# A change to a kernel

A Trainium2 kernel in Tile. Each change is traced through the code before it is run; then its result is given, and at the end why.

## The inputs

From the reference program:

~~~python
D_MODEL = 1024
BATCH = 1
SEQ = 512
DEPTH = 2
DEC_BATCH = 8
DEC_SEQ = 1
PAST_LEN = 2048
PAGE_SIZE = 128
N_A_LAYERS = DEPTH // 2
N_B_LAYERS = DEPTH - N_A_LAYERS
POOL_WINDOWS = (2, 4, 8, 16)
N_POOL_GROUPS = len(POOL_WINDOWS)
POOL_GROUP = D_MODEL // N_POOL_GROUPS
POOL_BUF = max(POOL_WINDOWS) - 1
HEAD_DIM = 64
N_HEADS = D_MODEL // HEAD_DIM
N_KV_HEADS = 4
GROUP = N_HEADS // N_KV_HEADS
KV_DIM = N_KV_HEADS * HEAD_DIM
WINDOW = 128
BLOCK = WINDOW
ROT_DIM = HEAD_DIM // 4
ROPE_THETA = 500000.0
D_FF = 2816
EPS = 1e-5
kernel_name = 'yoco_pool_swa_sink_macaron_step'
_drawn_inputs = setup_inputs
def setup_inputs(seed: int = 0) -> dict:
    key = jax.random.key(seed)
    ks = jax.random.split(key, 20)
    f32 = jnp.float32
    wb = min(WINDOW, PAST_LEN)
    nrm = lambda k, s, sc: jax.random.normal(k, s, f32) * sc
    return {
        'x_prompt': nrm(ks[0], (BATCH, SEQ, D_MODEL), 1.0),
        'x_sample': nrm(ks[1], (DEC_BATCH, DEC_SEQ, D_MODEL), 1.0),
        'state_pool': nrm(ks[2], (N_A_LAYERS, DEC_BATCH, POOL_BUF, D_MODEL), 1.0),
        'cache_k_win': nrm(ks[3], (DEC_BATCH, wb, N_KV_HEADS, HEAD_DIM), 1.0),
        'cache_v_win': nrm(ks[4], (DEC_BATCH, wb, N_KV_HEADS, HEAD_DIM), 1.0),
        'norm_g': 1.0 + nrm(ks[5], (DEPTH, 3, D_MODEL), 0.05),
        'ffn_w_gate': nrm(ks[6], (DEPTH, 2, D_MODEL, D_FF), D_MODEL ** -0.5),
        'ffn_w_up': nrm(ks[7], (DEPTH, 2, D_MODEL, D_FF), D_MODEL ** -0.5),
        'ffn_w_down': nrm(ks[8], (DEPTH, 2, D_FF, D_MODEL), D_FF ** -0.5),
        'pool_w': nrm(ks[9], (N_A_LAYERS, N_POOL_GROUPS, POOL_GROUP, POOL_GROUP), POOL_GROUP ** -0.5),
        'pool_scale': 1.0 + nrm(ks[10], (N_A_LAYERS, D_MODEL), 0.1),
        'kv_norm_g': 1.0 + nrm(ks[11], (D_MODEL,), 0.05),
        'w_kv': nrm(ks[12], (D_MODEL, 2 * KV_DIM), D_MODEL ** -0.5),
        'w_q': nrm(ks[13], (N_B_LAYERS, D_MODEL, N_HEADS * HEAD_DIM), D_MODEL ** -0.5),
        'w_o': nrm(ks[14], (N_B_LAYERS, N_HEADS * HEAD_DIM, D_MODEL), (N_HEADS * HEAD_DIM) ** -0.5),
        'attn_sinks': nrm(ks[15], (N_B_LAYERS, N_HEADS), 0.5),
        'final_norm_g': 1.0 + nrm(ks[16], (D_MODEL,), 0.05),
    }
def setup_inputs(seed=0):
    import zlib
    import numpy as np
    out = dict(_drawn_inputs(seed))
    spreads = {}
    factors = {'attn_sinks': 8.0}
    for name, (base, spread) in spreads.items():
        noise = np.random.default_rng([zlib.crc32(name.encode()), seed]).standard_normal(out[name].shape)
        drawn = base * np.exp(spread * noise) if base else spread * noise
        out[name] = __import__('jax').numpy.asarray(drawn.astype(out[name].dtype))
    for name, factor in factors.items():
        out[name] = (out[name] * factor).astype(out[name].dtype)
    return out
~~~

## The kernel

This version passes the check below. Parts that the changes do not touch are left out, as marked.

~~~python
import math
from contextlib import ExitStack
import numpy as np
import concourse.bass as bass
import concourse.tile as tile
from concourse import mybir
from concourse.masks import make_identity
from concourse._compat import with_exitstack
F32 = mybir.dt.float32
F32R = mybir.dt.float32r
I32 = mybir.dt.int32
AF = mybir.ActivationFunctionType
ALU = mybir.AluOpType
AX = mybir.AxisListType
P = 128
D = 1024
KT = 8
FF = 2816
SP = 512
NS = 8
TOK = SP + NS
TW = TOK + NS
H = TOK // 2
PARTS = (8, 8, 6)
LAG = 2
VLAG = 3
NH = 3
CUT = (slice(0, 384), slice(384, 520))
NPL = (4, 3, 2, 3)
HD = 64
NB = SP // P
WINS = (2, 4, 8, 16)
EPS = 1e-5
PAST = 2048
NEG = -1.0e30
C_MASK = 0
C_COS = C_MASK + 512
C_SIN = C_COS + TOK
C_SEL = C_SIN + TOK
C_AB = C_SEL + 32
C_CG = C_AB + 2
C_SG = C_CG + TOK
C_END = C_SG + TOK
B_G = 0
B_S = 512
B_T = 520
B_W = 776
# ... lines 48 to 88 left out
def rows(raw):
    return raw.rearrange("p k c -> p (k c)").rearrange("p (r k c) -> p r k c", r=2, k=KT)
class Weights:
    def __init__(self, nc, rawp, splp, chunks_ahead, ahead):
        self.nc, self.rawp, self.splp = nc, rawp, splp
        self.ca, self.ahead = chunks_ahead, ahead
        self.chunks, self.items = [], []
        self.nl = self.na = self.ns = self.ng = 0
        self.late = None
        self.stop = 10**9
        self.pin = lambda ins: ins
    def chunk(self, *dmas):
        self.chunks.append([list(dmas), None, None])
        return len(self.chunks) - 1
    def piece(self, ch, view):
        self.items.append([ch, view, None])
    def last(self):
        if self.late is not None:
            self.piece(*self.late)
            self.late = None
    def load(self, i):
        while self.nl <= min(i, len(self.chunks) - 1):
            self.begin(len(self.chunks[self.nl][0]))
            self.nl += 1
    def begin(self, n):
        c = self.chunks[self.nl]
        if c[1] is None:
            c[1] = self.rawp.tile([P, KT, 256], F32, tag="raw", name=f"raw{self.nl}")
        for f in c[0][:n]:
            f(c[1])
        c[0] = c[0][n:]
    def add_up(self, i):
        while self.na <= min(i, len(self.chunks) - 1):
            c = self.chunks[self.na]
            if c[2]:
                c[2](c[1])
            self.na += 1
    def sums(self, ch, again):
        G, V, tmp = self.nc.gpsimd, self.nc.vector, {}
        def blk(raw, r, c):
            return rows(raw)[:, r - 1, 4 * c - 4 : 4 * c, :]
        def loaded(raw):
            s1 = self.splp.tile([P, 4, P], F32, tag="S", name="S", bufs=4)
            tmp[1] = s1
            again(s1)
            G.dma_start(s1, blk(raw, 2, 2), accum_op=ALU.add)
            G.dma_start(blk(raw, 2, 1), blk(raw, 1, 1), accum_op=ALU.add)
        self.chunks[ch][2] = loaded
        def s2(raw):
            V.tensor_tensor(blk(raw, 1, 1), blk(raw, 1, 1), tmp[1], op=ALU.add)
            return blk(raw, 1, 1)
        def s4(raw):
            V.tensor_tensor(blk(raw, 1, 2), blk(raw, 1, 2), blk(raw, 1, 1), op=ALU.add)
            return blk(raw, 1, 2)
# ... lines 143 to 150 left out
    def _split(self, i):
        nc = self.nc
        while self.ns <= min(i, len(self.items) - 1):
# ... lines 154 to 158 left out
            wh = self.splp.tile([P, 4, P], F32R, tag="wh", name="wh")
            wl = self.splp.tile([P, 4, P], F32R, tag="wl", name="wl")
# ... lines 161 to 170 left out
            self.ns += 1
    def get(self):
        self._split(self.ng)
        w = self.items[self.ng][2]
        self.ng += 1
        return w
    def prefetch(self):
        self._split(min(self.ng - 1 + self.ahead, self.stop))
@with_exitstack
def yoco_step(ctx, tc, ins, outs):
# ... lines 181 to 184 left out
    V, S, T = nc.vector, nc.scalar, nc.tensor
    cp = ctx.enter_context(tc.tile_pool(name="cp", bufs=1))
    big = ctx.enter_context(tc.tile_pool(name="big", bufs=8))
    rawp = ctx.enter_context(tc.tile_pool(name="rawp", bufs=3))
    splp = ctx.enter_context(tc.tile_pool(name="splp", bufs=6))
    psp = ctx.enter_context(tc.tile_pool(name="psp", bufs=4, space=bass.MemoryType.PSUM))
    cnt = [0]
    def duo():
        cnt[0] += 1
        return psp.tile([P, 2, 512], F32, tag="ps", name=f"ps{cnt[0]}")
    def ps():
        return duo()[:, 0, :]
    def pair(tags, shape, dtype=F32R):
        return tuple(big.tile(shape, dtype, tag=t, name=t) for t in tags)
    XX, TT, HH = ("xh", "xl"), ("th", "tl"), ("hh", "hl")
    def later(ins):
        return tc.keep_in_program_order(ins)
    ordered = [False]
    def seq(ins):
        return later(ins) if ordered[0] else ins
    def split(dst, src, scale=None):
        hi, lo = dst
        if scale is None:
            seq(S.activation(hi, src, AF.Copy))
            seq(V.tensor_tensor(lo, src, hi.bitcast(F32), op=ALU.subtract))
        else:
            seq(S.activation(hi, src, AF.Copy, scale=scale))
            seq(V.scalar_tensor_tensor(lo, src, scale, hi.bitcast(F32), op0=ALU.mult, op1=ALU.subtract))
    ordered = [False]
    def seq(ins):
        return later(ins) if ordered[0] else ins
    def split(dst, src, scale=None):
        hi, lo = dst
        if scale is None:
            S.activation(hi, src, AF.Copy)
            V.tensor_tensor(lo, src, hi.bitcast(F32), op=ALU.subtract)
        else:
            S.activation(hi, src, AF.Copy, scale=scale)
            V.scalar_tensor_tensor(lo, src, scale, hi.bitcast(F32), op0=ALU.mult, op1=ALU.subtract)
    def later(ins):
        return tc.keep_in_program_order(ins)
    W = Weights(nc, rawp, splp, 2, 5)
    def ld(dst, src):
        return lambda raw: later(nc.sync.dma_start(dst(raw), src))
    def plain(ch, kt, col):
        n = (kt + 1) // 2
        for k0, k1 in ((0, n), (n, kt)):
            W.piece(ch, lambda raw, k0=k0, k1=k1: raw[:, k0:k1, col : col + P])
            W.last()
# ... lines 234 to 303 left out
    ident = cp.tile([P, P], F32, name="ident")
    make_identity(nc, ident)
    ones = cp.tile([P, P], F32, name="ones")
    V.memset(ones, 1.0)
    eps = cp.tile([P, 1], F32, name="eps")
    nc.gpsimd.memset(eps, EPS)
    acc = cp.tile([P, TW], F32, name="acc")
    V.memset(acc[:, TOK:], 0.0)
    x = [cp.tile([P, TOK], F32, name=f"x{k}") for k in range(KT)]
    gT = cp.tile([P, 72], F32, name="gT")
    def gcol(n, k):
        return gT[:, n * 8 + k : n * 8 + k + 1]
    N_KV, N_FIN, N_PS = 6, 7, 8
    r_tok = cp.tile([P, 8], F32, name="r_tok")
    R = cp.tile([P, TOK], F32, name="R")
    def hcols(t, hf):
        return t[:, hf * H : (hf + 1) * H]
    def halves(t):
        return t.rearrange("p (h c) -> p h c", h=2)
    def square(k, pool, tag, order=lambda ins: ins):
        sq = pool.tile([P, TOK], F32, tag=tag, name="sq", bufs=1 if tag == "rp0" else 2)
        order(S.activation(sq, x[k], AF.Square))
        if k == 0:
            order(V.tensor_copy(acc[:, :TOK], sq))
        else:
            order(V.tensor_tensor(acc[:, :TOK], acc[:, :TOK], sq, op=ALU.add))
    pss_ = [None]
    nsb = [4]
    def rstd_tok():
# ... lines 333 to 337 left out
        v, y, t_ = (cp.tile([P, 5], F32, tag=n, name=n) for n in ("nv", "ny", "nt"))
# ... lines 339 to 346 left out
    def rstd_samples():
        pr2 = pss_[0][:, 0, 8 : 8 + NS]
        seq(T.matmul(pr2, r_tok[:, 4:5].broadcast_to([P, P]), ident[:, 112:120], start=True, stop=True))
        seq(S.copy(R[:, SP:], pr2))
    def rstd_all():
        pr, pr2 = pss_[0][:, 1, :], pss_[0][:, 0, 8 : 8 + NS]
        for t in range(4):
            T.matmul(
                pr[:, t * P : (t + 1) * P], r_tok[:, t : t + 1].broadcast_to([P, P]), ident, start=True, stop=True
            )
        T.matmul(pr2, r_tok[:, 4:5].broadcast_to([P, P]), ident[:, 112:120], start=True, stop=True)
        S.copy(R[:, :SP], pr)
        S.copy(R[:, SP:], pr2)
    def terms(w, xx):
        return ((w[0], xx[0]), (w[0], xx[1]), (w[1], xx[0]))
    def mm(w, kk, mov, banks, first, last, halves=(0, 1), pin=seq):
        for i, (a, b) in enumerate(terms(w, mov)):
            for hf in halves:
                ins = T.matmul(
                    banks[:, hf, :H],
                    a[:, kk, :],
                    hcols(b, hf),
                    start=(first and i == 0),
                    stop=(last and i == 2),
                )
                pin(ins)
    def mm_tile(mov, banks, prefetch=True):
        nk = len(mov)
        n = (nk + 1) // 2
        for k0, k1 in ((0, n), (n, nk)):
            w = W.get()
            if prefetch:
                W.prefetch()
            for k in range(k0, k1):
                mm(w, k - k0, mov[k], banks, k == 0, k == nk - 1)
    def product(mov, bank, more=False):
        w = W.get()
        W.prefetch()
        for kk in range(4):
# ... lines 386 to 394 left out
    def hidden(g, hs):
        hp = pair(hs.tags, [P, TOK])
        split(hp, g)
        hs.append(hp)
    class Hidden(list):
        def __init__(self, tags):
            self.tags = tags
    copied, there = [], [False]
    def known():
        there[0] = True
        while copied:
            copied.pop(0)()
    def plain_tile(tmp, mov, hs, hooks):
        pg, pu = duo(), duo()
        for k0 in (0, 4):
            for banks in (pg, pu):
                w = W.get()
                W.prefetch()
                for k in range(k0, k0 + 4):
                    mm(w, k - k0, mov[k], banks, k == 0, k == KT - 1)
                if hooks:
                    hooks.pop(0)()
        plain_end(tmp, pg, pu, hs)
    def plain_end(tmp, pg, pu, hs):
        g = tmp.tile([P, TOK], F32, tag="g", name="g")
        t = tmp.tile([P, TOK], F32, tag="t", name="t")
        if not there[0]:
            S.copy(halves(g), pg[:, :, :H])
            S.copy(halves(t), pu[:, :, :H])
            def rest():
                V.tensor_tensor(g, g, R, op=ALU.mult)
                S.activation(g, g, AF.Silu)
                V.scalar_tensor_tensor(g, t, -1.0, g, op0=ALU.mult, op1=ALU.mult)
                hidden(g, hs)
            copied.append(rest)
        else:
            V.tensor_tensor(halves(g), pg[:, :, :H], halves(R), op=ALU.mult)
# ... lines 432 to 435 left out
    def finish():
        if unfinished:
            unfinished.pop()()
    def strassen_tile(tmp, xx, tt, hs):
        B = lambda src, ks, hf: [tuple(hcols(z, hf) for z in src[k]) for k in ks]
        lo, up = range(4), range(4, 8)
        g = tmp.tile([P, TOK], F32, tag="g", name="g")
        t = tmp.tile([P, TOK], F32, tag="t", name="t")
        sa = tmp.tile([P, TOK], F32, tag="sa", name="sa")
        sb = tmp.tile([P, H], F32, tag="sb", name="sb", bufs=nsb[0])
# ... lines 446 to 460 left out
        def rest():
            V.tensor_tensor(hcols(g, 1), sb, hcols(t, 1), op=ALU.mult)
            product(B(tt, up, 1), a, True)
            V.tensor_tensor(hcols(g, 0), a[:, :H], hcols(t, 0), op=ALU.mult)
            hidden(g, hs)
        unfinished.append(rest)
    def sums(tmp, n, tt):
        for k in range(4):
            xa = tmp.tile([P, TOK], F32, tag="sa", name="xa")
            xb = tmp.tile([P, TOK], F32, tag="sa", name="xb")
            for kk, xn in ((k, xa), (k + 4, xb)):
                S.activation(xn, x[kk], AF.Copy, scale=gcol(n, kk))
            t12 = tmp.tile([P, TOK], F32, tag="sb", name="t12", bufs=nsb[0])
            t34 = tmp.tile([P, TOK], F32, tag="sb", name="t34", bufs=nsb[0])
# ... lines 475 to 486 left out
    def ffn(fi, tmp, mov, hooks, tt, tags, after, before_last=None, first=None, by_parts=None, hold=False):
        j = 0
        for pi, n in enumerate(PARTS):
# ... lines 490 to 504 left out
            def add(m, bank, hfs):
                c = slice(hfs[0] * H, (hfs[-1] + 1) * H)
                u = tmp.tile([P, TOK], F32, tag="sb", name="u", bufs=nsb[0])[:, c]
                parts = lambda z: z.rearrange("p (h c) -> p h c", c=H)
                pin = later if last and hold and m == KT - 1 else seq
                pin(V.tensor_tensor(parts(u), bank[:, hfs[0] : hfs[-1] + 1, :H], parts(R[:, c]), op=ALU.mult))
                pin(V.scalar_tensor_tensor(x[m][:, c], u, -0.5, x[m][:, c], op0=ALU.mult, op1=ALU.add))
# ... lines 512 to 515 left out
            for m in (0, 1):
                for k0, k1 in ((0, nk), (nk, n)):
                    w = W.get()
                    for k in range(k0, min(k1, n - 1)):
                        mm(w, k - k0, hs[k], banks[m], k == 0, False)
                    finish()
                late.append((w, m))
            for w, m in late:
                mm(w, n - 1 - nk, hs[n - 1], banks[m], False, True)
# ... lines 525 to 539 left out
            for i in range(2 * rest):
                m, c = KT - rest + i % rest, CUT[i // rest]
                if i < rest:
                    ws[m] = W.get(), W.get()
                bank = ps()[:, : c.stop - c.start]
                for k in range(n):
# ... lines 546 to 551 left out
                def add_part():
                    u = tmp.tile([P, TOK], F32, tag="sb", name="u", bufs=nsb[0])[:, : c.stop - c.start]
                    seq(V.tensor_tensor(u, bank, R[:, c], op=ALU.mult))
                    seq(V.scalar_tensor_tensor(x[m][:, c], u, -0.5, x[m][:, c], op0=ALU.mult, op1=ALU.add))
                by_parts(m, i // rest, add_part)
    def ff_pool():
        return tc.tile_pool(name="ff", bufs=2)
    def deferred(n, tmp, tag, tags, lst, w=TOK, hold=False):
        def f(k):
            z = pair(tags, [P, w])
            if hold and k == KT - 1:
                square(k, tmp, tag, later)
            split(tuple(a[:, :TOK] for a in z), x[k], gcol(n, k))
            lst.append(z)
            if not hold or k < KT - 1:
                square(k, tmp, tag)
        return f
    def start_hooks(tmp, n, tt, late):
        steps = sums(tmp, n, tt)
        step = lambda: next(steps, None)
        there[0] = False
        none = lambda: None
        def norm():
            rstd_tok()
            step()
        def norm_all():
            rstd_all()
            known()
        return [none] * late + [norm, none, norm_all] + [step] * 7
    mov1 = []
    with ff_pool() as tmp:
        xv = x_prompt[0].rearrange("(b p) c -> p b c", p=P)
        xt = {}
        def load_x(eng, c, b2):
            xt[c, b2] = big.tile([P, 2, 256], F32, tag=TT[b2], name="xt")
            later(eng.dma_start(xt[c, b2], xv[:, 2 * b2 : 2 * b2 + 2, c * 256 : (c + 1) * 256]))
        grow = tmp.tile([48, P], F32, tag="g", name="grow")
        grow2 = tmp.tile([24, P], F32, tag="g", name="grow2")
        later(nc.scalar.dma_start(grow, norm_g.rearrange("l n (k p) -> (l n k) p", p=P)))
        xs = [big.tile([NS, 512], F32, tag=t, name="xs") for t in HH]
# ... lines 592 to 596 left out
        warm = cp.tile([P, 1], F32, name="warm")
# ... lines 598 to 609 left out
        sinks = cp.tile([P, 64], F32, name="sinks")
        nsinks = cp.tile([P, 64], F32, name="nsinks")
        sink_s = cp.tile([P, 2], F32, name="sink_s")
        sraw = cp.tile([P, 16], F32, name="sraw")
# ... lines 614 to 619 left out
        def x_tile(k):
# ... lines 621 to 633 left out
            later(V.scalar_tensor_tensor(xl, x[k], gcol(0, k), xh.bitcast(F32), op0=ALU.mult, op1=ALU.subtract))
            mov0.append((xh, xl))
        W.pin = later
        first = duo(), duo()
        x_tile(0)
        ws = [W.get()]
        x_tile(1)
        ws.append(W.get())
        for k in range(KT):
            if k == 3:
                ws = [ws[0], ws[1], W.get(), W.get()]
            for o, banks in enumerate(first):
                mm(ws[k // 4 * 2 + o], k % 4, mov0[k], banks, k == 0, k == KT - 1, pin=later)
# ... lines 647 to 657 left out
        sel = cp.tile([P, 34], F32, name="sel")
        sts = cp.tile([P, KT, NS], F32, name="sts")
        def pool_prep():
            wp3 = pool_w[0].rearrange("g (k p) c -> p (g k) c", p=P)
            def raw(shape, src):
                r = splp.tile(shape, F32, tag="S", name="pr", bufs=4)
                nc.scalar.dma_start(r, src)
                return r
# ... lines 666 to 679 left out
            for i in range(4):
                raws.append(raw([P, 2, 256], wp3[:, 2 * i : 2 * i + 2, :]))
            for i in range(4):
                prep["w", i] = pair(TT, [P, 2, 256])
                split(prep["w", i], raws[i])
                raws.append(raw([P, 512], bands[:, i, :512]))
                yield
            for i in range(4):
                G = big.tile([P, B_T], F32R, tag="th", name="G")
                S.activation(G[:, :512], raws[4 + i], AF.Copy)
                prep["G", i] = G
                raws.append(raw([P, B_W - 512], bands[:, i, 512:]))
            yield
            for i in range(4):
                S.activation(prep["G", i][:, 512:], raws[8 + i][:, : B_T - 512], AF.Copy)
                bt = big.tile([P, 2, 256], F32R, tag="tl", name="bt")
# ... lines 696 to 699 left out
        after = deferred(1, tmp, "g", XX, mov1, TW, True)
        ffn(0, tmp, mov0, start_hooks(tmp, 0, tt, 2), tt, HH, after, pool_prep(), first, hold=True)
    with tc.tile_pool(name="pm", bufs=2) as pm:
# ... lines 703 to 705 left out
        r5 = pm.tile([P, 1], F32, name="r5", bufs=1)
        def zt(gi):
# ... lines 708 to 711 left out
            for tau in range(5):
                o = banks[tau // 2][:, (tau % 2) * 256 : (tau % 2) * 256 + 256]
                views.append(o)
                n = 0
                for kk in range(2):
# ... lines 717 to 722 left out
        def zt_evac(views):
            zh = pm.tile([P, 5, 256], F32R, tag="zh", name="zh")
            zl = pm.tile([P, 5, 256], F32R, tag="zl", name="zl")
            for tau in range(5):
                split((zh[:, tau, :], zl[:, tau, :]), views[tau], r_tok[:, tau : tau + 1] if tau < 4 else r5)
            return zh, zl
        def band(gi, zz):
            zh, zl = zz
            Gt, (th, tl) = prep["G", gi], (prep["T", gi][:, 0, :], prep["T", gi][:, 1, :])
            G = lambda c: Gt[:, B_G + c : B_G + c + 256]
            for mi in range(2):
# ... lines 734 to 758 left out
                split(z, x[m], gcol(2, m))
                mov2.append(z)
        mov2 = []
        hx = pm.tile([P, KT, P], F32, name="hx", bufs=1)
# ... lines 763 to 783 left out
        for a in range(2):
# ... lines 785 to 787 left out
            hrow = splp.tile([120, 512], F32, tag="S", name="hrow", bufs=4)
# ... lines 789 to 807 left out
    kvp = kvs.enter_context(tc.tile_pool(name="kvp", bufs=1))
    kT2 = kvp.tile([P, 2, TOK], F32, tag="kT", name="kT")
    kT = [kT2[:, g, :] for g in range(2)]
    vtok = kvp.tile([P, NB, 256], F32, name="vtok")
    knew = kvp.tile([NS, 256], F32, name="knew")
    vnew = kvp.tile([NS, 256], F32, name="vnew")
    swap = [i + 8 if i < 8 else i - 8 if i < 16 else i for i in range(32)]
    def rope(out, banks, cosr, sinr, pool, tags):
        n = 1 if tags[0] == "rp0" else 2
        raw = pool.tile([P, TOK], F32, tag=tags[0], name="rp0", bufs=n)
        sw = pool.tile([P, TOK], F32, tag=tags[1], name="rp1", bufs=n)
        S.copy(halves(raw), banks[:, :, :H])
        V.tensor_tensor(out, raw, cosr, op=ALU.mult)
        V.stream_shuffle(sw, raw, swap)
        V.tensor_tensor(sw, sw, sinr, op=ALU.mult)
        V.tensor_tensor(out, out, sw, op=ALU.add)
    mov4 = []
    nsb[0] = 3
    with ff_pool() as tmp:
# ... lines 827 to 833 left out
        cs = rawp.tile([P, 2, TOK], F32, tag="raw", name="cs")
        nc.scalar.dma_start(cs.rearrange("p a t -> p (a t)"), consts[:, C_COS : C_COS + 2 * TOK])
        def kv_pass(after):
            banks = [duo() for _ in range(2)]
            for k0 in (0, 4):
                ws = [W.get(), W.get()]
                W.prefetch()
                for k in range(k0, k0 + 4):
                    for w, bk in zip(ws, banks):
                        mm(w, k - k0, movk[k], bk, k == 0, k == KT - 1)
                    after(k)
            return banks
        def during_k(k):
            if k == 1:
                rstd_tok()
            if k == 3:
                rstd_all()
        mov3, tt = [], {}
        steps = sums(tmp, 3, tt)
        def during_v(k):
            mov3.append(pair(HH, [P, TOK]))
            split(mov3[k], x[k], gcol(3, k))
            if k >= 4:
                next(steps)
# ... lines 858 to 863 left out
        vT = [tmp.tile([P, TOK], F32, tag="g", name="vT") for g in range(2)]
        for g in range(2):
            V.tensor_tensor(halves(vT[g]), vb[g][:, :, :H], halves(R), op=ALU.mult)
        def outputs():
            win = tmp.tile([P, 256], F32, tag="t", name="win")
# ... lines 869 to 890 left out
        def attention_prep():
            for i in range(4):
                kc.append(splp.tile([P, 2, 256], F32, tag="S", name="kc", bufs=4))
# ... lines 894 to 896 left out
            for i in range(4):
                z = pair(("tl", "tl"), [P, SP])
                if i < 2:
                    kk.append(z)
                    split(z, kT[i][:, :SP])
                else:
                    vv.append(tuple(a.rearrange("p (b c) -> p b c", b=2) for a in z))
                    split(vv[-1], vtok[:, 2 * i - 4 : 2 * i - 2, :])
                if i:
                    yield
            for i in range(4):
                pk = ps()
                for j in range(4):
                    T.transpose(pk[:, j * P : (j + 1) * P], kc[i][:, j // 2, (j % 2) * P : (j % 2 + 1) * P], ident)
                S.copy(kc[i].rearrange("p b c -> p (b c)"), pk)
                yield
        step = lambda: next(steps, None)
        hooks = [step, outputs] + [step] * 4
        ffn(2, tmp, mov3, hooks, tt, XX, deferred(4, tmp, "g", HH, mov4), attention_prep())
    nsb[0] = 4
    mov5, mov6 = [], []
    with tc.tile_pool(name="at", bufs=2) as at:
        cst = at.tile([P, 512], F32, name="cst", bufs=1)
        nc.scalar.dma_start(cst, consts[:, C_MASK : C_MASK + 512])
        csq = at.tile([64, 2, TOK], F32, name="csq", bufs=1)
        nc.scalar.dma_start(csq.rearrange("p a t -> p (a t)"), consts[:64, C_CG : C_CG + 2 * TOK])
        cosq, sinq = csq[:, 0, :], csq[:, 1, :]
        qz = [at.tile([P, 2, 4, NS], F32, name=f"qz{g}", bufs=1) for g in range(2)]
        for g in range(2):
            nc.gpsimd.memset(qz[g], 0.0)
        nr8 = at.tile([P, NB], F32, name="nr8", bufs=1)
        oS = at.tile([P, KT, NS], F32, name="oS", bufs=1)
        oT, qraw = [], {}
        def q_half(banks, k0):
            w = W.get()
            W.prefetch()
            for k in range(k0, k0 + 4):
                mm(w, k - k0, mov4[k], banks, k == 0, k == KT - 1)
        swap16 = [i + 8 if i % 16 < 8 else i - 8 for i in range(32)]
        turned = {}
        def strips(z):
            return [z[e * 64 : e * 64 + 16, :] for e in range(2)]
        def q_evac(t, banks):
            qraw[t] = big.tile([P, TOK], F32, tag="th", name="qraw")
            later(S.copy(halves(qraw[t]), banks[:, :, :H]))
            if t % 2 == 0:
                turned[t // 2] = at.tile([64, TOK], F32, tag="qT", name="qG", bufs=1)
            for e, rows in enumerate(strips(qraw[t])):
                o = t % 2 * 32 + e * 16
                nc.sync.dma_start(turned[t // 2][o : o + 16, :], rows)
        def q_turn(s):
            G = turned[s]
            sw = at.tile([64, TOK], F32, tag="rp0", name="rp1", bufs=1)
            seq(V.stream_shuffle(sw, G, swap16))
            seq(V.tensor_tensor(G, G, cosq[:64], op=ALU.mult))
            seq(V.tensor_tensor(sw, sw, sinq[:64], op=ALU.mult))
            seq(V.tensor_tensor(G, G, sw, op=ALU.add))
            for t in (2 * s, 2 * s + 1):
                for e, rows in enumerate(strips(qraw[t])):
                    o = t % 2 * 32 + e * 16
                    if e:
                        nc.gpsimd.dma_start(rows, G[o : o + 16, :])
                    else:
                        nc.sync.dma_start(rows, G[o : o + 16, :])
        def q_split(t):
            qq[t] = pair(XX, [P, SP])
            split(qq[t], qraw[t][:, :SP])
            for e in range(2):
                rows = slice(e * 64, e * 64 + 64)
                nc.gpsimd.tensor_copy(qz[t // 4][rows, e, t % 4, :], qraw[t][rows, SP:])
        class Unit:
            def __init__(self, t, h):
                self.t, self.h = t, h
                self.bs = (2 * h, 2 * h + 1)
            def scores(self):
                qh, ql = qq[self.t]
                kh, kl = kk[self.t // 4]
                pe = duo()
                self.pe = (pe[:, 0, :], pe[:, 1, :])
                for bi, b in enumerate(self.bs):
                    n = 256 if b else P
                    qc = slice(b * P, (b + 1) * P)
                    kc_ = slice(max(b - 1, 0) * P, max(b - 1, 0) * P + n)
                    for i, (q_, k_) in enumerate(((qh, kh), (ql, kh), (qh, kl))):
                        for e in range(2):
                            rows = slice(e * 64, e * 64 + 64)
                            o = self.pe[e][:, bi * 256 : bi * 256 + n]
                            seq(T.matmul(o, q_[rows, qc], k_[rows, kc_], start=(i == 0), stop=(i == 2)))
            def softmax(self):
                c0 = self.t * 8 + self.h * 4
                nm, self.den = (at.tile([P, 4], F32, tag=n, name=n) for n in ("nm", "den"))
                pool = at if (2 * self.t + self.h) % 3 < 2 else kvp
                sm = pool.tile([P, 2, TOK], F32, tag="sm" if pool is at else "kT", name="sm")
                sm = sm.rearrange("p b (e c) -> p (b e) c", e=2)
                seq(V.tensor_copy(sm[:, :, 256], nsinks[:, c0 : c0 + 4]))
                self.sms = []
                for i in range(4):
                    bi, e = i // 2, i % 2
                    b = self.bs[bi]
                    n = 256 if b else P
                    mk = C_MASK + 256 if b else C_MASK
                    self.sms.append(sm[:, i, 256 - n :])
                    seq(
                        V.tensor_tensor_reduce(
                            out=sm[:, i, 256 - n : 256],
                            in0=self.pe[e][:, bi * 256 : bi * 256 + n],
                            in1=cst[:, mk : mk + n],
                            op0=ALU.add,
                            op1=ALU.min,
                            scale=nr8[:, b : b + 1],
                            scalar=nsinks[:, c0 + i : c0 + i + 1],
                            accum_out=nm[:, i : i + 1],
                        )
                    )
                for i in range(4):
                    z = sm[:, i, 256 - (256 if self.bs[i // 2] else P) : 257]
                    seq(
                        S.activation(
                            z, z, AF.Exp, scale=-1.0, bias=nm[:, i : i + 1], accum_out=self.den[:, i : i + 1]
                        )
                    )
            def scale(self):
                den = self.den
                seq(V.reciprocal(den, den))
                for i in range(4):
                    p_ = self.sms[i][:, : 256 if self.bs[i // 2] else P]
                    seq(V.tensor_scalar(p_, p_, den[:, i : i + 1], None, op0=ALU.mult))
            def turn(self):
                self.pts = []
                both = duo()
                for bi, b in enumerate(self.bs):
                    for kt in (0,) if b == 0 else (0, 1):
                        for e in range(2):
                            seq(
                                T.transpose(
                                    both[:, bi, kt * 256 + e * P : kt * 256 + (e + 1) * P],
                                    self.sms[2 * bi + e][:, kt * P : (kt + 1) * P],
                                    ident,
                                )
                            )
                for bi, b in enumerate(self.bs):
                    n = 512 if b else 256
                    pp = pair(XX, [P, 512])
                    split(tuple(z[:, :n] for z in pp), both[:, bi, :n])
                    self.pts.append(pp)
            def values(self):
                gp = self.t // 4
                po = ps()
                for bi, b in enumerate(self.bs):
                    kts = (0,) if b == 0 else (0, 1)
                    pth, ptl = self.pts[bi]
                    n = 0
                    for kt in kts:
                        kb_ = max(b - 1, 0) + kt
                        kc_ = slice(kt * 256, kt * 256 + 256)
                        vs = slice(gp * P, (gp + 1) * P)
                        vh, vl = (z[:, kb_ % 2, vs] for z in vv[kb_ // 2])
                        for a, p_ in ((vh, pth), (vl, pth), (vh, ptl)):
                            seq(
                                T.matmul(
                                    po[:, bi * 256 : (bi + 1) * 256],
                                    a,
                                    p_[:, kc_],
                                    start=(n == 0),
                                    stop=(n == 3 * len(kts) - 1),
                                )
                            )
                            n += 1
                po3 = po.rearrange("p (b e q) -> p b e q", b=2, e=2)
                if self.h == 0:
                    oT.append(big.tile([P, SP], F32, tag="th", name="oT"))
                for e in range(2):
                    rows = slice(e * 64, e * 64 + 64)
                    dst = oT[self.t][rows, self.bs[0] * P : (self.bs[1] + 1) * P].rearrange("p (b q) -> p b q", b=2)
                    seq(S.copy(dst, po3[rows, :, e, :]))
        qb, qq = {}, {}
        def q_part(t, h):
            if h == 0:
                qb[t] = duo()
            q_half(qb[t], 4 * h)
        ordered[0], W.pin = True, later
        later(S.activation(warm, ones[:, 0:1], AF.Exp))
        for h in (0, 1):
            q_part(0, h)
        q_evac(0, qb[0])
        rstd_tok()
        q_part(1, 0)
        seq(V.tensor_scalar(nr8, r_tok[:, :NB], -0.125, None, op0=ALU.mult))
        q_part(1, 1)
        q_evac(1, qb[1])
        rstd_samples()
        rs8 = at.tile([P, NS], F32, name="rs8", bufs=1)
        seq(V.tensor_scalar(rs8, R[:, SP:], 0.125, None, op0=ALU.mult))
        q_part(2, 0)
        q_part(2, 1)
        q_turn(0)
        q_evac(2, qb[2])
        q_part(3, 0)
        q_split(0)
        q_split(1)
        q_parts = {n: (3 + (n + 1) // 2, (n + 1) % 2) for n in range(9)}
        q_evacs = {0: 3, 2: 4, 4: 5, 6: 6, 8: 7}
        q_turns = {1: 1, 5: 2, 9: 3}
        q_splits = {2: (2,), 3: (3,), 6: (4,), 7: (5,), 10: (6, 7)}
        prT = at.tile([P, P], F32, name="prT", bufs=1)
        sT = at.tile([P, P], F32, name="sT", bufs=1)
        sT4 = sT.rearrange("p (b g i) -> p g b i", b=NS, g=2)
        def sample_scores(g, b0):
            pk = ps()
            for b in range(b0, b0 + 4):
                c0 = (b - b0) * 8
                keys = kc[b // 2][:, b % 2, g * P : (g + 1) * P]
                seq(T.matmul(pk[:, c0 : c0 + 8], keys, qz[g][:, :, :, b], start=True, stop=True))
            seq(
                V.tensor_tensor(
                    sT4[:, g, b0 : b0 + 4, :],
                    pk[:, :32].rearrange("p (b i) -> p b i", b=4),
                    rs8[:, b0 : b0 + 4].unsqueeze(2).broadcast_to([P, 4, 8]),
                    op=ALU.mult,
                )
            )
        def sample_softmax():
            pd = ps()
            seq(T.transpose(pd[:, :P], sT, ident))
            smx = at.tile([P, 4], F32, name="smx", bufs=1)
            pr = at.tile([P, P], F32, name="pr", bufs=1)
            seq(V.tensor_reduce(smx[:, 0:1], pd[:, :P], axis=AX.X, op=ALU.max))
            seq(V.scalar_tensor_tensor(smx[:, 1:2], smx[:, 0:1], -1.0, sink_s[:, 1:2], op0=ALU.mult, op1=ALU.min))
            seq(S.activation(pr, pd[:, :P], AF.Exp, bias=smx[:, 1:2], accum_out=smx[:, 2:3]))
            seq(S.activation(smx[:, 3:4], sink_s[:, 0:1], AF.Exp, bias=smx[:, 1:2]))
            seq(V.tensor_tensor(smx[:, 2:3], smx[:, 2:3], smx[:, 3:4], op=ALU.add))
            seq(V.reciprocal(smx[:, 2:3], smx[:, 2:3]))
            seq(V.tensor_scalar(pr, pr, smx[:, 2:3], None, op0=ALU.mult))
            return pr
        def sample_turn(pr):
            pk = ps()
            seq(T.transpose(pk[:, :P], pr, ident))
            seq(V.tensor_copy(prT, pk[:, :P]))
        def sample_values(b0):
            pk = ps()
            for b in range(b0, b0 + 4):
                for g in range(2):
                    c0 = b * 16 + g * 8
                    o = pk[:, c0 - b0 * 16 : c0 - b0 * 16 + 8]
                    seq(T.matmul(o, vc[0][:, b, g * P : (g + 1) * P], prT[:, c0 : c0 + 8], start=True, stop=True))
            pO5 = pk[:, :64].rearrange("p (b t e i) -> p e t i b", b=4, t=2, e=2)
            for e in range(2):
                rows = slice(e * 64, e * 64 + 64)
                for g in range(2):
                    seq(V.tensor_copy(oS[rows, g * 4 : g * 4 + 4, b0 : b0 + 4], pO5[rows, e, g, :, :]))
        def o_split():
            t = len(mov5)
            z = pair(HH, [P, TOK])
            split(tuple(a[:, :SP] for a in z), oT[t])
            mov5.append(z)
        def o_samples(t):
            split(tuple(a[:, SP:TOK] for a in mov5[t]), oS[:, t, :])
        parts = {}
        def o_part(m, k0, halves_=(0, 1), after=None):
            if m not in parts:
                parts[m] = duo(), W.get()
            bank, w = parts[m]
            if len(parts) == 1:
                W.prefetch()
            for k in range(k0, k0 + 4):
                mm(w, k - k0, mov5[k], bank, k == k0, k == k0 + 3, halves_)
            if halves_[-1] == 1:
                seq(V.tensor_tensor(halves(x[m]), bank[:, :, :H], halves(x[m]), op=ALU.add))
                del parts[m]
                if after is not None:
                    after(m)
        pr_s, vc = [], []
        def load_values():
            vc.append(rawp.tile([P, NS, 256], F32, tag="raw", name="vc"))
            later(nc.sync.dma_start(vc[0], cache_v.rearrange("b s g d -> s b (g d)")))
            nc.gpsimd.dma_start(vc[0][0:1], vnew)
        jobs = {
            8: [lambda: sample_scores(0, 0)],
            9: [lambda: sample_scores(0, 4)],
            11: [lambda: sample_scores(1, 0), lambda: sample_scores(1, 4)],
            12: [lambda: pr_s.append(sample_softmax()), lambda: o_part(0, 0, (0,))],
            13: [lambda: sample_turn(pr_s[0]), lambda: o_part(1, 0, (0,))],
            14: [lambda: sample_values(0), lambda: sample_values(4)],
            15: [lambda: o_part(0, 0, (1,)), lambda: o_part(1, 0, (1,))],
            16: [lambda: o_part(2, 0), lambda: o_part(3, 0)],
            17: [lambda: o_part(4, 0), lambda: o_part(5, 0)],
            18: [lambda: o_part(6, 0), lambda: o_part(7, 0)],
        }
        o_splits = {9: (0,), 10: (1,), 11: (2, 3), 13: (4,), 15: (5,), 17: (6,), 18: (7,)}
        units = [Unit(n // 2, n % 2) for n in range(2 * KT)]
        for n in range(2 * KT + VLAG):
            if n < 2 * KT:
                units[n].scores()
                units[n].softmax()
            if 1 <= n <= 2 * KT:
                units[n - 1].scale()
            if n in q_parts:
                q_part(*q_parts[n])
            if LAG <= n < 2 * KT + LAG:
                units[n - LAG].turn()
            if n == 18:
                units[n - VLAG].values()
            for job in jobs.get(n, ()):
                job()
            if VLAG <= n < 18:
                units[n - VLAG].values()
            if n in q_evacs:
                q_evac(q_evacs[n], qb[q_evacs[n]])
            if n in q_turns:
                q_turn(q_turns[n])
            for t in q_splits.get(n, ()):
                q_split(t)
            if n == 4:
                load_values()
            for t in o_splits.get(n, ()):
                o_split()
                if n > 14:
                    o_samples(t)
            if n == 14:
                for t in range(len(mov5)):
                    o_samples(t)
        ordered[0], W.pin = False, lambda ins: ins
        later(S.activation(warm, ones[:, 0:1], AF.Silu))
        after_o = deferred(5, at, "rp0", XX, mov6)
        for m in range(KT):
            o_part(m, 4, after=after_o)
    kvs.close()
    with ff_pool() as tmp:
        tt = {}
        yt = [tmp.tile([P, 4, 512], F32, name="yt", bufs=1)]
        ys = []
        xgs, waiting = {}, []
        def turn(k, t0=0, t1=5):
            pd = duo()
            pa, pb = pd[:, 0, :], pd[:, 1, :]
            for t in range(t0, min(t1, 4)):
                seq(T.transpose(pa[:, t * P : (t + 1) * P], xgs[k][:, t * P : (t + 1) * P], ident))
            if t1 > 4:
                seq(T.transpose(pb[:, :P], xgs[k][:, 392:520], ident))
            def out(one, other):
                if k == 4 and len(yt) < 2:
                    yt.append(rawp.tile([P, 4, 512], F32, tag="raw", name="yt1"))
                if t1 > 4 and k % 4 == 0:
                    ys.append(big.tile([P, 512], F32, tag=XX[k // 4], name="ys"))
                cols = slice((k % 4) * P, (k % 4 + 1) * P)
                dst = yt[k // 4][:, t0 : min(t1, 4), cols]
                src = pa.rearrange("p (t c) -> p t c", t=4)[:, t0 : min(t1, 4), :]
                seq(one(dst, src))
                if t1 > 4:
                    seq(other(ys[k // 4][:, cols], pb[:, :P]))
            return out
        engines = ((V.tensor_copy, S.copy), (S.copy, V.tensor_copy))
        def scaled(k, c):
            if k not in xgs:
                xgs[k] = tmp.tile([P, TOK], F32, tag=("t", "sa")[k % 2], name="xg")
            seq(S.activation(xgs[k][:, c], x[k][:, c], AF.Copy, scale=gcol(N_FIN, k)))
        def final_after(k):
            square(k, tmp, "g")
            scaled(k, slice(0, TOK))
            if k == 1:
                later(S.activation(warm, ones[:, 0:1], AF.Sqrt))
            waiting.append(k)
            if len(waiting) > 2:
                k = waiting.pop(0)
                turn(k)(*engines[k % 2])
        def scale(y, z, r, on_act):
            if on_act:
                seq(S.activation(y, z, AF.Copy, scale=r))
            else:
                seq(V.tensor_scalar(y, z, r, None, op0=ALU.mult))
        def store(t, a, on_act, late=None):
            y = yt[a][:, t, :] if t < 4 else ys[a]
            r = r_tok[:, t : t + 1]
            if late is None:
                scale(y, y, r, on_act)
            else:
                scale(y[:, :P], y[:, :P], r, on_act)
                scale(y[:, P:], late, r, on_act)
            cols = slice(a * 512, (a + 1) * 512)
            if t < 4:
                seq(nc.sync.dma_start(y_prompt[0, t * P : (t + 1) * P, cols], y))
            else:
                seq(nc.scalar.dma_start(y_sample[:, 0, cols], ys[a][120:128, :]))
        lates = []
        def turn_late(k):
            if not lates:
                lates.append(duo())
            o = slice((k - KT + NH) * P, (k - KT + NH + 1) * P)
            seq(T.transpose(lates[0][:, 0, o], xgs[k][:, 384:512], ident))
            seq(T.transpose(lates[0][:, 1, o], xgs[k][:, 392:520], ident))
        def squared(k, i):
            c = CUT[i]
            sq = tmp.tile([P, TOK], F32, tag="g", name="sq")
            seq(S.activation(sq[:, c], x[k][:, c], AF.Square))
            scaled(k, c)
            return sq, lambda: seq(V.tensor_tensor(acc[:, c], acc[:, c], sq[:, c], op=ALU.add))
        def rstd_final(t0, t1, sq=None, between=lambda: None):
            zs = [acc] + ([] if sq is None else [sq])
            pss = ps()[:, t0:t1] if sq is None else duo()[:, :, 0]
            for z in zs:
                for t in range(t0, t1):
                    lo = t * P if t < 4 else 392
                    o = pss[:, t - t0 : t - t0 + 1]
                    seq(T.matmul(o, z[:, lo : lo + P], ones[:, 0:1], start=(z is acc), stop=(z is zs[-1])))
            v, y, t_ = (cp.tile([P, 5], F32, tag=n, name=n)[:, t0:t1] for n in ("nv", "ny", "nt"))
            seq(S.activation(y, pss, AF.Sqrt, scale=1.0 / D, bias=eps))
            seq(V.tensor_scalar(v, pss, 1.0 / D, EPS, op0=ALU.mult, op1=ALU.add))
            between()
            seq(V.reciprocal(y, y))
            seq(V.tensor_tensor(t_, y, y, op=ALU.mult))
            seq(V.scalar_tensor_tensor(t_, t_, -0.5, v, op0=ALU.mult, op1=ALU.mult))
            seq(V.scalar_tensor_tensor(r_tok[:, t0:t1], t_, 1.5, y, op0=ALU.add, op1=ALU.mult))
        todo = {}
        def final_part(k, i, add):
            first, second, last = (k == KT - NH + j for j in range(3))
            if i and second:
                add()
                rstd_final(0, 3)
                todo["7"] = turn(k + 1, 0, 3)
                _, plus = squared(k, i)
                todo["b"]()
                todo["7"](S.copy, None)
                plus()
                store(0, 0, False)
                store(0, 1, True)
                return
            add()
            sq, plus = squared(k, i)
            if i and last:
                turn_late(KT - 3)
                turn_late(KT - 2)
                store(1, 0, False)
                todo["sq"] = sq
            elif i:
                todo["a"]()
                todo["6"](S.copy, None)
                todo["b"] = plus
            elif last:
                todo["a"], todo["6"] = plus, turn(k - 1, 0, 3)
            else:
                plus()
                if waiting:
                    j = waiting.pop(0)
                    turn(j)(*engines[j % 2])
                if second:
                    turn(k - 1, 0, 3)(V.tensor_copy, None)
        ffn(3, tmp, mov6, start_hooks(tmp, 5, tt, 1), tt, HH, final_after, by_parts=final_part)
        def between():
            turn_late(KT - 1)
            store(1, 1, True)
            store(2, 0, False)
        rstd_final(3, 5, todo["sq"], between)
        store(2, 1, True)
        store(3, 0, False)
        store(3, 1, True, lates[0][:, 0, : 3 * P])
        store(4, 1, False, lates[0][:, 1, : 3 * P])
        store(4, 0, False)
_INS = ['x_prompt', 'x_sample', 'state_pool', 'cache_k_win', 'cache_v_win', 'norm_g', 'ffn_w_gate', 'ffn_w_up',
        'ffn_w_down', 'pool_w', 'pool_scale', 'kv_norm_g', 'w_kv', 'w_q', 'w_o', 'attn_sinks', 'final_norm_g']
_OUTS = [((1, 512, 1024), 'float32'), ((8, 1, 1024), 'float32'), ((1, 1, 15, 1024), 'float32'),
         ((1, 8, 15, 1024), 'float32'), ((1, 128, 4, 64), 'float32'), ((1, 128, 4, 64), 'float32'),
         ((8, 128, 4, 64), 'float32'), ((8, 128, 4, 64), 'float32')]
def kernel(**inputs):
    import concourse.bacc as _bacc
    import concourse.tile as _tile
    from concourse.bass_utils import run_bass_kernel_spmd as _run
    nc = _bacc.Bacc("TRN2", target_bir_lowering=False, num_devices=1)
    arrays, args = {}, []
    c, band = shape_constants()
    given = {name: np.ascontiguousarray(inputs[name]) for name in _INS}
    given["consts"], given["bands"] = c, band
    for name, a in given.items():
        arrays[f"in_{name}_dram"] = a
        args.append(nc.dram_tensor(f"in_{name}_dram", a.shape, mybir.dt.from_np(a.dtype), kind="ExternalInput").ap())
    outs = []
    for i, (shape, dtype) in enumerate(_OUTS):
        dt = mybir.dt.from_np(np.dtype(dtype))
        outs.append(nc.dram_tensor(f"out_{i}_dram", shape, dt, kind="ExternalOutput").ap())
    with _tile.TileContext(nc, schedule_with_timeline_sim=True) as tc:
        yoco_step(tc, args, outs)
    r = _run(nc, [arrays], core_ids=[0])
    return tuple(r.results[0][f"out_{i}_dram"] for i in range(len(_OUTS)))
~~~

## The check

Each version is built for the chip and then run in the instruction-level simulator with its race detector on. The run must end, and the outputs must be finite and agree with the reference within bounds. A version can fail by a data race, a semaphore race, a deadlock, NaN or inf, wrong values, a read of memory that it has not written, or a refusal by the build. The simulator fills memory that was never written with NaN and refuses most reads of bytes that still belong to an earlier tile. Tile gives a tile its slot at its first write; tiles of one tag take their slots in the order in which the code first writes them, while other ready work may be reordered; a deadlock over slots is found when the kernel is built. The race detector takes semaphore waits and drains, with what follows from them, as order. Queue order serves between TensorE's matmuls and transposes, except in the row-tile case below; on another engine it does not order a compute instruction's write after an earlier compute instruction's read, whatever the distance. It also counts as data races, when nothing orders them, two engines on one PSUM bank and 32-partition quadrant, reads included; two matmuls from different row tiles of one tiling mode into one bank and quadrant; and two Pool instructions in which different Q7 cores both read or both write the same 16 partitions, the cores being counted from each operand's start partition. A wait on an engine's compute instruction covers its earlier compute instructions. Most reads of SBUF or PSUM bytes last written under another tensor's name are refused, padding included.

## Change 1, to the kernel above

~~~diff
--- before.py
+++ after.py
@@ -1094,10 +1094,10 @@
         q_part(3, 0)
         q_split(0)
         q_split(1)
-        q_parts = {n: (3 + (n + 1) // 2, (n + 1) % 2) for n in range(9)}
-        q_evacs = {0: 3, 2: 4, 4: 5, 6: 6, 8: 7}
-        q_turns = {1: 1, 5: 2, 9: 3}
-        q_splits = {2: (2,), 3: (3,), 6: (4,), 7: (5,), 10: (6, 7)}
+        q_parts = {0: (3, 1), 1: (4, 0), 2: (4, 1), 3: (5, 0), 4: (5, 1), 6: (6, 0), 7: (6, 1), 8: (7, 0), 9: (7, 1)}
+        q_evacs = {0: 3, 2: 4, 4: 5, 7: 6, 9: 7}
+        q_turns = {1: 1, 5: 2, 10: 3}
+        q_splits = {2: (2,), 3: (3,), 6: (4, 5), 11: (6, 7)}
         prT = at.tile([P, P], F32, name="prT", bufs=1)
         sT = at.tile([P, P], F32, name="sT", bufs=1)
         sT4 = sT.rearrange("p (b g i) -> p g b i", b=NS, g=2)
@@ -1171,18 +1171,18 @@
             later(nc.sync.dma_start(vc[0], cache_v.rearrange("b s g d -> s b (g d)")))
             nc.gpsimd.dma_start(vc[0][0:1], vnew)
         jobs = {
-            8: [lambda: sample_scores(0, 0)],
-            9: [lambda: sample_scores(0, 4)],
-            11: [lambda: sample_scores(1, 0), lambda: sample_scores(1, 4)],
-            12: [lambda: pr_s.append(sample_softmax()), lambda: o_part(0, 0, (0,))],
-            13: [lambda: sample_turn(pr_s[0]), lambda: o_part(1, 0, (0,))],
-            14: [lambda: sample_values(0), lambda: sample_values(4)],
+            5: [lambda: sample_scores(0, 0)],
+            10: [lambda: sample_scores(0, 4)],
+            11: [lambda: o_part(0, 0, (0,))],
+            12: [lambda: sample_scores(1, 0), lambda: sample_scores(1, 4)],
+            13: [lambda: pr_s.append(sample_softmax()), lambda: o_part(1, 0, (0,))],
+            14: [lambda: sample_turn(pr_s[0]), lambda: sample_values(0), lambda: sample_values(4)],
             15: [lambda: o_part(0, 0, (1,)), lambda: o_part(1, 0, (1,))],
             16: [lambda: o_part(2, 0), lambda: o_part(3, 0)],
             17: [lambda: o_part(4, 0), lambda: o_part(5, 0)],
             18: [lambda: o_part(6, 0), lambda: o_part(7, 0)],
         }
-        o_splits = {9: (0,), 10: (1,), 11: (2, 3), 13: (4,), 15: (5,), 17: (6,), 18: (7,)}
+        o_splits = {9: (0, 1), 10: (2, 3), 13: (4,), 15: (5,), 17: (6,), 18: (7,)}
         units = [Unit(n // 2, n % 2) for n in range(2 * KT)]
         for n in range(2 * KT + VLAG):
             if n < 2 * KT:
~~~

### Trace

1. The diff, hunk by hunk.
 - `q_parts`: n=0..4 keep (3,1),(4,0),(4,1),(5,0),(5,1); the old n=5..8 entries (6,0),(6,1),(7,0),(7,1) move to n=6..9. Touches PSUM tag "ps" (4 slots of 2 banks) and the weight stream.
 - `q_evacs`: q_evac(6) moves n=6→7, q_evac(7) n=8→9. Touches `big` tag "th" and `at` tag "qT" (bufs=1).
 - `q_turns`: turn 3 moves 9→10. Touches "rp0" and "qT".
 - `q_splits`: q_split(5) moves 7→6; (6,7) moves 10→11. Touches "xh"/"xl" and `qz`.
 - `jobs`: sample_scores(0,0) 8→5; (0,4) 9→10; (1,0),(1,4) 11→12; softmax 12→13; sample_turn 13→14; o_part(0,0,(0,)) 12→11.
 - `o_splits`: o_split of oT[1] moves 10→9. Touches "hh"/"hl" and reads "th".

2. Is each q part complete before its evacuation? Within an iteration q_part precedes q_evac. (6,0) at n=6, (6,1) at n=7, q_evac(6) at n=7 after it. (7,0) at 8, (7,1) at 9, q_evac(7) at 9. The old formula gave n=5:(6,0), 6:(6,1), 7:(7,0), 8:(7,1), so all eight halves still appear once and in the same order, which matches the W.get order among Q weights.

3. Does the weight stream still meet o_part in order? `o_part` calls `W.get()` on first use of m. The last q get is at n=9, and the first o get is o_part(0) at n=11, then o_part(1) at n=13. The get order is Q tile 7, then O 0, O 1: unchanged. The prefetch in `o_part` runs when len(parts)==1, so at o_part(0), n=11, and not at m=1 (len 2). The same calls are made, at the same place in the get sequence.

4. Does raw-chunk use conflict with `load_values`? `vc` takes a "raw" slot (3) at n=4, its first write by a DMA at that point. Before, at n=4, gets had reached (5,1); now n=0..4 are the same. So the chunk loads before and after `vc` keep their order. `vc` is read by sample_values at n=14 in both versions. Its release is at n=14, and later chunks that want its slot are loaded by prefetches at the same gets (n=15 on is unchanged). The gets that precede n=14 are the same set, so no new chunk waits on vc earlier than before.

5. Is everything read by sample_scores(0,0) at n=5 written? It reads `qz[0][:, :, :, b]`, all four t columns 0..3, for b=0..3. q_split(0), q_split(1) run before the loop; q_split(2) at n=2, q_split(3) at n=3. So qz[0] is complete at n=3. The q_turns 0 (before the loop) and 1 (n=1, rows of t=2,3) precede. `kc` comes from attention_prep, whose printed end copies `S.copy(kc[i]..., pk)` in the ffn. `rs8` is written before the loop. sT4[:,0,0:4] is written. This closes.

6. sample_scores(1,·) at n=12 needs qz[1], t=4..7: q_split(4),(5) at n=6, (6,7) at n=11. Jobs run before q_splits in an iteration, and 12 > 11. Formerly 10 against 11. This closes.

7. Does q_split(5) at n=6 follow its turn? q_turn(2) covers t=4,5 and runs at n=5, needing q_evac(5) at n=4. It holds. q_turn(3) at n=10 needs q_evac(6) at 7 and q_evac(7) at 9. q_split(6,7) at n=11 follows. For qT with bufs=1: turned[3] is created at t=6, first written by the DMA at n=7, after q_turn(2)'s reads at n=5; the slot's previous tile has all its readers earlier in the code.

8. Are scores served? Unit 2t needs qq[t] before n=2t. scores run at the start of the iteration. qq[4] at 6 <8; qq[5] at 6 <10; qq[6] at 11, unit 12 at n=12; qq[7] at 11, unit 14. Python-wise all entries exist.

9. Slots of XX ("xh","xl", 8 each): who writes them, and when? The tags hold qq pairs and two `pts` per turn. Slots are taken in first-write order. Sequence: qq0, qq1; n=0,1: none; n=2: turn unit 0 gives 2 pts, then qq2; n=3: 2 pts, qq3; n=4: 2; n=5: 2; n=6: 2, qq4, qq5; n=7: 2; n=8: 2; n=9: 2; n=10: 2; n=11: 2, qq6, qq7; n=12: 2.
 Liveness must be counted, as freed slots come from a pool. qq[t] is read until scores of unit 2t+1 at n=2t+1. pts of unit u are made at u+2 and read at u+3 (after turn in that iteration).

10. Count live XX at each point. At n the turn writes 2 while the previous 2 pts are still unread (values come later in the iteration), so 4 pts are live at a turn. At n=6 turn: qq3 is live (units 6,7 use t=3), plus 4 pts: 5. After values(3): 2 pts + qq3 + qq4 + qq5 = 5. At n=7 turn: qq3 read done at its scores; pts 4 + qq4, qq5 = 6. At n=8..11: qq4, qq5 + 4 = 6, then less. At n=11: scores of unit 11 free qq5; turn gives 4; then 2 + qq6, qq7 = 4. At n=2: qq0 freed, qq1 + 2 + qq2 = 4. The maximum is 6 or so of 8, so no slot deadlock with a free pool; by ring, what counts is the tile 8 back. At n=6, qq5 is number: qq0,1 (0,1); pts 2,3; qq2 4; pts 5,6; qq3 7; pts 8,9; 10,11; 12,13; qq4 14; qq5 15. qq5 takes qq3's place (15−8=7), and qq3 is read by scores of unit 7 at n=7.

11. Would that ring case deadlock? Old order: qq4 14 at n=6, pts 15,16 at n=7 (turn after scores(7)), with 15 taking slot of 7 — freed at n=7's scores. In the new version qq5's split at n=6 would, under a strict ring, wait on scores(7), which sits later on TensorE; and the split's S.activation is in program order before softmax(7) on ScalarE. scores(7) on TensorE needs `duo()` slots, and its PSUM is freed by earlier units' reads. The question is whether the allocator is a ring. The pool page describes "allocate slots from free pool", so a freed slot serves whichever it is; with 5 live, three slots are free at n=6. By free pool, qq5 is given one of them. No wait on scores(7) arises.

12. "th" tag (8 slots): qraw[t], oT[t], and the two earlier `pair(("tl","tl"))` do not use "th". qraw[t] is read until q_split(t); oT[t] is created at values h=0 of unit 2t, n=2t+3, and read by o_split(t). Earlier "th" tiles, such as `prep["G"]` and tt tiles, belong to finished phases. Live: n=9: qraw 6,7 + oT 0..3 (oT3 first written at n=9): 6; n=11: oT4 written at n=11's values while qraw6,7 are freed only later in that iteration by q_split(6,7). o_split(0,1) at n=9 releases oT0, oT1, and (2,3) at n=10 releases oT2, oT3. So at n=11: qraw6, qraw7, oT4: 3 live. Earlier: n=7: oT0..2 plus qraw6; fine.

13. Is oT fully written when split? oT[0] by units 0,1 (n=3,4); oT[1] by units 2,3 (n=5,6): before n=9. oT[2] by units 4,5 (n=7,8); oT[3] by units 6,7, values at n=9,10. At n=10 values runs before o_splits in the iteration, so o_split(3) at n=10 follows values(unit 7). The old entry took it at n=11. oT[3] is complete and `t=len(mov5)` runs 0,1,2,3 in order. Unit 9 etc. follow.

14. o_part(0,0,(0,)) at n=11 reads mov5[0..3], half 0, `hcols(b,0)` = columns 0..259. Those were split over `a[:, :SP]` at n=9, 10: all exist. Half 1, columns 260..519, needs the sample columns, written at n=14 by `o_samples` for every mov5, and read at n=15. At n=14, sample_values(0),(4) run in jobs, and `o_samples` for t=0..4 after them. o_split(5..7) for n>14 add their own. mov5 has 5 entries at n=14 (9:2, 10:2, 13:1). Fine.

15. The "hh"/"hl" tags (8): mov5 pairs need slots held by mov4 (deferred(4,…, HH, mov4) makes 8 pairs). mov4 is read by q_half until the last part. The o_split at n=9 writes mov5[0] and mov5[1]. When is mov4[k] freed? q_part(7,1) at n=9 reads mov4[4..7]; q_part(7,0), now at n=8, reads mov4[0..3] last. In iteration 9, q_part precedes o_splits, so all mov4 readers are in code before the splits. Each waits on TensorE instructions earlier in program order: no cycle.

16. PSUM "ps": 4 slots. Which tiles are held across iterations? qb[t] from h=0 to evac. The new n=1→2, 3→4, 6→7, 8→9. The old was held 5→6, 7→8. Also o_part(0) bank is held from n=11 to n=15, and o_part(1) from n=13 to 15; formerly from 12 and 13. Transient per iteration: scores' pe (read by softmax in the same iteration), turn's `both`, values' po, sample pk. At n=11: bank0 + pe + both + po = 4, each transient freed within its iteration. At n=12: bank0, pe, both, two sample pk, po; the reuse waits on earlier readers only. At n=13: bank0 held, then bank1; pe, both, pd, po share two slots, as at the old n=13 (pe, both, sample_turn pk, po).

17. Does a two-slot squeeze deadlock at n=14? Order: scores pe(14), softmax, scale, turn both(12), sample_turn pk, sample_values pk, pk, values po(11). Each holder's reader is in code before the next allocation: pe by softmax V ops, both by splits, pk by `V.tensor_copy(prT…)`, pk by oS copies, po by S.copy. In old n=14: pe, both, pk, pk, po. One more transient changes no cycle.

18. Engine order under `seq`: can a reader pinned behind something be later than the needer? All readers named come before the needing allocation in code, and the waits for these PSUM slots point backwards in code, so they close no cycle. The Pool `tensor_copy` for qz and the `nc.gpsimd.dma_start` of q_turn are not pinned but depend only on earlier items.

19. sample path races: prT is written in sample_turn at n=14 then read by sample_values matmuls; Tile tracks this RAW. sT full: halves g=0 b 0..3 (n=5), 4..7 (n=10), g=1 at n=12; transposed at n=13. `pr` is scaled, then transposed at n=14. Only group 0's first half is early; sT is one tile with bufs=1, and its first write is now at n=5, of a slot in `at` not shared with another tag.

20. qz[0] read at n=5 and n=10 while Pool writes qz[1] only, another tile; the two rows ranges 0..63 and 64..127 per q_split belong to different cores and columns, as before. q_split(4) and (5) back to back on Pool: e=0 covers partitions 0..63 and e=1 64..127. Two successive Pool copies with e=1 then e=0 start at partitions 64 and 0. With cores counted from the start partition, core 0 takes partitions 64..79 in e=1 and 0..15 in e=0: same-partition pairs are always served by the same core, since each partition always falls at the same offset. No clash.

21. Left out: _split and attention_prep, whose unseen lines the change does not touch; "wh"/"wl" weight slots keep get order, but splits are pinned by W.pin and prefetch runs 5 ahead. At n=11 o_part(0)'s prefetch splits weights up to `ng-1+5`, needing slots of weights already used by q parts (6 slots): w0 of o_part(0) is held to n=15. The window of six items beginning at O 0 fits 6, the same as when it ran at n=12; the raw chunks it needs depend on vc only as before.

22. The weight view needs one more check: a chunk load at n=11's prefetch could need vc's slot, which frees at n=14, with `_split` on ScalarE/VectorE pinned before the softmax(13) that vc's readers need. Formerly the same prefetch sat at n=12, also before sample_softmax's dependents at n=13, 14 (though listed after the softmax of n=12). There the V/S split waiting for a chunk behind vc would equally have blocked `V.tensor_copy(prT…)` at n=13, so such a dependence would already have been a cycle. It therefore is not present.

23. Weighing: no read loses its writer, no slot count exceeds its bufs, and the waits for the PSUM slots point backwards. The riskiest new access is q_split(5) at n=6 in the "xh"/"xl" slots, closed by five live tiles of eight with slots taken from a free pool; next is o_split(3) at n=10, closed by `values()` standing before `o_splits` in the loop. The forecast is a pass, with residual doubt on slot order.

Verdict before the run: it passes the check (chance of passing: 80 in 100).

### Result

The version passed the check.

## Why change 1 passed

A near version read memory that it had not written, or went out of bounds:

~~~text
RuntimeError: Attempt to read data for sbuf tensor hh_16036 (id: 2291) accessed memory that's potentially conflicting with
  - hh_14501 (line 198, id: 2083)
~~~

From that version to this one:

~~~diff
--- before.py
+++ after.py
@@ -1095,8 +1095,8 @@
         q_split(0)
         q_split(1)
-        q_parts = {0: (3, 1), 1: (4, 0), 2: (4, 1), 3: (5, 0), 5: (5, 1), 6: (6, 0), 7: (6, 1), 8: (7, 0), 9: (7, 1)}
-        q_evacs = {0: 3, 2: 4, 5: 5, 7: 6, 9: 7}
-        q_turns = {1: 1, 6: 2, 10: 3}
-        q_splits = {2: (2,), 3: (3,), 7: (4, 5), 11: (6, 7)}
+        q_parts = {0: (3, 1), 1: (4, 0), 2: (4, 1), 3: (5, 0), 4: (5, 1), 6: (6, 0), 7: (6, 1), 8: (7, 0), 9: (7, 1)}
+        q_evacs = {0: 3, 2: 4, 4: 5, 7: 6, 9: 7}
+        q_turns = {1: 1, 5: 2, 10: 3}
+        q_splits = {2: (2,), 3: (3,), 6: (4, 5), 11: (6, 7)}
         prT = at.tile([P, P], F32, name="prT", bufs=1)
         sT = at.tile([P, P], F32, name="sT", bufs=1)
@@ -1172,13 +1172,15 @@
             nc.gpsimd.dma_start(vc[0][0:1], vnew)
         jobs = {
-            8: [lambda: sample_scores(0, 0)],
+            5: [lambda: sample_scores(0, 0)],
             10: [lambda: sample_scores(0, 4)],
-            13: [lambda: sample_scores(1, 0), lambda: sample_scores(1, 4)],
-            14: [lambda: pr_s.append(sample_softmax())],
-            15: [lambda: sample_turn(pr_s[0])],
-            16: [lambda: sample_values(0), lambda: sample_values(4)],
+            11: [lambda: o_part(0, 0, (0,))],
+            12: [lambda: sample_scores(1, 0), lambda: sample_scores(1, 4)],
+            13: [lambda: pr_s.append(sample_softmax()), lambda: o_part(1, 0, (0,))],
+            14: [lambda: sample_turn(pr_s[0]), lambda: sample_values(0), lambda: sample_values(4)],
+            15: [lambda: o_part(0, 0, (1,)), lambda: o_part(1, 0, (1,))],
+            16: [lambda: o_part(2, 0), lambda: o_part(3, 0)],
+            17: [lambda: o_part(4, 0), lambda: o_part(5, 0)],
+            18: [lambda: o_part(6, 0), lambda: o_part(7, 0)],
         }
-        o_parts = {11: (0,), 12: (1,), 13: (2,), 14: (3,), 15: (4,), 16: (5,), 17: (6,), 18: (7,)}
-        o_splits = {9: (0,), 10: (1, 2, 3), 13: (4,), 15: (5,), 17: (6,), 18: (7,)}
         o_splits = {9: (0, 1), 10: (2, 3), 13: (4,), 15: (5,), 17: (6,), 18: (7,)}
         units = [Unit(n // 2, n % 2) for n in range(2 * KT)]
@@ -1191,6 +1193,4 @@
             if n in q_parts:
                 q_part(*q_parts[n])
-            for m in o_parts.get(n, ()):
-                o_part(m, 0)
             if LAG <= n < 2 * KT + LAG:
                 units[n - LAG].turn()
@@ -1211,7 +1211,7 @@
             for t in o_splits.get(n, ()):
                 o_split()
-                if n > 16:
+                if n > 14:
                     o_samples(t)
-            if n == 16:
+            if n == 14:
                 for t in range(len(mov5)):
                     o_samples(t)
~~~

The place most easily broken is the sample columns of `mov5`. `o_split` fills only `a[:, :SP]`, columns 0..511. Columns 512..519 come later from `o_samples`, once `sample_values` has written `oS`. `mm` with half 1 reads `hcols(b, hf)`, columns 260..519, so it needs them; half 0 reads 0..259 and does not.

In this version `o_part(0, 0, (0,))` at n=11 and `o_part(1, 0, (0,))` at n=13 read half 0 only. `o_samples` runs for `mov5[0..4]` under `if n == 14`, and half 1 follows at n=15. Later splits take their samples at once under `if n > 14`.

The near version ran `o_part(m, 0)` with both halves from n=11, while `if n == 16` wrote the samples. The matmul therefore read columns 512..519 of a new "hh" tile whose bytes were still under an older name. The message names `hh_16036` against `hh_14501`; likely a `mov5` tile over a `mov4` tile, since `mov4` uses the same tags. The deciding rule, that most reads of bytes last written under another tensor's name are refused, comes from the check and the message; the column ranges come from the code.

On a chip. No chip run of this version is shown, and a pass in the simulator leaves that open.

The trace in hindsight. Step 14 decided it: half 0 at n=11, samples at n=14, half 1 at n=15.

False words:
- Step 2, "all eight halves": `q_parts` holds nine, (3, 1) and the eight of tiles 4 to 7.
- Step 3, "not at m=1 (len 2)": true at n=13, but at n=15 `del parts[0]` leaves length 1, so `o_part(1, 0, (1,))` prefetches.
- Step 12, "the two earlier `pair(("tl","tl"))`": `for i in range(4)` makes four pairs.
- Step 16, "pe, both, pd, po share two slots": at n=13 bank1 is first written after pd, so pe, both and pd have three slots and only po meets two.
- Step 20, "always served by the same core": `memset(qz[g], 0.0)` starts at partition 0, so core 4 serves partition 64, which is core 0's in the e=1 copy. Those lines are unchanged and also in the passing kernel; a wait likely orders them. The same step's "belong to different cores" is false too: counted from the start partition, the rows 0..63 and 64..127 both fall to cores 0 to 3.

Step 1 omits `o_split` 2 and 3 moving from 11 to 10. Step 11 assumed a free pool; steps 21 and 22 lean on unseen `_split`. The pass settles that no slot deadlock arises in the build.

To carry over. When matmuls are moved earlier over a tile that is filled in two column ranges by separate calls, compute the columns each half reads and check that the later fill precedes every half that reaches them.
